# A change to a kernel

A Trainium2 kernel in Tile. Each change is traced through the code before it is run; then its result is given, and at the end why.

## The inputs

From the reference program:

~~~python
D_MODEL = 1024
BATCH = 1
SEQ = 2048
DEPTH = 1
MLA_HEADS = 8
Q_LORA_RANK = 256
KV_LORA_RANK = 256
QK_NOPE_DIM = 64
QK_ROPE_DIM = 32
V_HEAD_DIM = 64
ROPE_THETA = 10000.0
Q_BLOCK = 128
SWA_HEADS = 8
SWA_KV_HEADS = 2
SWA_HEAD_DIM = 64
WINDOW = 128
BAND_BLOCK = 128
MIX_WIDTH = MLA_HEADS * V_HEAD_DIM + SWA_HEADS * SWA_HEAD_DIM
IN_SPLITS = (Q_LORA_RANK, KV_LORA_RANK, QK_ROPE_DIM,
             SWA_HEADS * SWA_HEAD_DIM, SWA_KV_HEADS * SWA_HEAD_DIM, SWA_KV_HEADS * SWA_HEAD_DIM)
IN_WIDTH = sum(IN_SPLITS)
D_FF = 2816
CONV_WIDTH = 3
LN_EPS = 1e-5
RMS_EPS = 1e-6
DEEPNORM_ALPHA = (2.0 * DEPTH) ** 0.25
DEEPNORM_BETA = (8.0 * DEPTH) ** -0.25
NEG_BIG = -1e30
kernel_name = "hybrid_mla_swa_convffn_deepnorm"
_drawn_inputs = setup_inputs
def setup_inputs(seed: int = 0) -> dict:
    key = jax.random.key(seed)
    ks = jax.random.split(key, 20)
    f32 = jnp.float32
    def nrm(k, shape, scale):
        return jax.random.normal(k, shape, f32) * scale
    x = jax.random.normal(ks[0], (BATCH, SEQ, D_MODEL), f32)
    positions = jnp.broadcast_to(jnp.arange(SEQ, dtype=jnp.int32)[None, :], (BATCH, SEQ))
    return {
        "x": x,
        "positions": positions,
        "w_in": nrm(ks[1], (D_MODEL, IN_WIDTH), D_MODEL ** -0.5),
        "q_norm_g": 1.0 + nrm(ks[2], (Q_LORA_RANK,), 0.02),
        "w_q_b": nrm(ks[3], (Q_LORA_RANK, MLA_HEADS * (QK_NOPE_DIM + QK_ROPE_DIM)), Q_LORA_RANK ** -0.5),
        "kv_norm_g": 1.0 + nrm(ks[4], (KV_LORA_RANK,), 0.02),
        "w_kv_b": nrm(ks[5], (KV_LORA_RANK, MLA_HEADS * (QK_NOPE_DIM + V_HEAD_DIM)), KV_LORA_RANK ** -0.5),
        "swa_sinks": nrm(ks[6], (SWA_HEADS,), 0.5),
        "w_o": nrm(ks[7], (MIX_WIDTH, D_MODEL), MIX_WIDTH ** -0.5) * DEEPNORM_BETA,
        "ln1_g": 1.0 + nrm(ks[8], (D_MODEL,), 0.02),
        "ln1_b": nrm(ks[9], (D_MODEL,), 0.02),
        "w_up": nrm(ks[10], (D_MODEL, 2 * D_FF), D_MODEL ** -0.5),
        "conv_w": nrm(ks[11], (CONV_WIDTH, 1, 2 * D_FF), CONV_WIDTH ** -0.5),
        "conv_b": nrm(ks[12], (2 * D_FF,), 0.02),
        "w_down": nrm(ks[13], (D_FF, D_MODEL), D_FF ** -0.5) * DEEPNORM_BETA,
        "ln2_g": 1.0 + nrm(ks[14], (D_MODEL,), 0.02),
        "ln2_b": nrm(ks[15], (D_MODEL,), 0.02),
    }
def setup_inputs(seed=0):
    import zlib
    import numpy as np
    out = dict(_drawn_inputs(seed))
    spreads = {}
    factors = {'q_norm_g': 8.0,
     'kv_norm_g': 8.0,
     'swa_sinks': 21.689,
     'ln1_g': 2.852,
     'ln1_b': 2.734,
     'conv_b': 6.418,
     'ln2_g': 8.252,
     'ln2_b': 8.231}
    for name, (base, spread) in spreads.items():
        noise = np.random.default_rng([zlib.crc32(name.encode()), seed]).standard_normal(out[name].shape)
        drawn = base * np.exp(spread * noise) if base else spread * noise
        out[name] = __import__('jax').numpy.asarray(drawn.astype(out[name].dtype))
    for name, factor in factors.items():
        out[name] = (out[name] * factor).astype(out[name].dtype)
    return out
~~~

## The kernel

This version passes the check below. Parts that the changes do not touch are left out, as marked.

~~~python
import math
from contextlib import ExitStack
import numpy as np
import concourse.bacc as bacc
import concourse.bass as bass
import concourse.tile as tile
from concourse import mybir
from concourse.bass_utils import run_bass_kernel_spmd
from concourse.masks import make_identity
F32 = mybir.dt.float32
F32R = mybir.dt.float32r
I32 = mybir.dt.int32
# ... lines 13 to 15 left out
PSUM = bass.MemoryType.PSUM
DRAM = bass.MemoryType.DRAM
P = 128
S = 2048
D = 1024
NT = S // P
KD = D // P
# ... lines 23 to 33 left out
W = 128
DFF = 2816
NF = DFF // P
W_IN = 1312
TH = S // 2
NTH = TH // P
KH = KD // 2
NP = NF // 2
# ... lines 42 to 47 left out
PASSES = ((0, 0), (0, 1), (1, 0))
# ... lines 49 to 55 left out
class Mla:
# ... lines 57 to 59 left out
        self.pts, self.outs, self.late = {}, {}, []
# ... lines 61 to 70 left out
        self.sm = pool("a_s", 4)
        self.ptp = pool("a_pt", 6)
        self.psS = pool("aS", 2, space=PSUM)
        self.psT = pool("aT", 3, space=PSUM)
# ... lines 75 to 83 left out
    def pool_split(self, dst, t, n):
        nc = self.nc
        stg = self.sm.tile([P, 512], F32, name="stg", bufs=2)[0:n]
        sv = stg if len(dst[0].shape) == 2 else stg.rearrange("p (k q) -> p k q", k=4)
# ... lines 88 to 92 left out
        t = (ps or self.psT).tile([P, 512], F32, name="T")
# ... lines 94 to 104 left out
    def prep_k(self, h, c, ps=None):
# ... lines 106 to 116 left out
    def prep_q(self, h, c, ps=None):
# ... lines 118 to 121 left out
        t = self.psT.tile([P, 512], F32, name="T")
# ... lines 123 to 131 left out
    def values(self, h, c, g):
# ... lines 133 to 136 left out
        pt = self.pts.pop((h, c, g))
# ... lines 138 to 142 left out
    def values_out(self, h, c):
# ... lines 144 to 146 left out
        up = self.sm.tile([64, 512], F32, name="ovu", bufs=2)
# ... lines 148 to 152 left out
    def period(self, cur, prev, av, extra):
        nc = self.nc
        if cur:
# ... lines 156 to 170 left out
            sums = self.sm.tile([P, 2], F32, name="sums")
# ... lines 172 to 190 left out
        late, self.late = self.late, []
# ... lines 192 to 212 left out
    def ahead(self):
# ... lines 214 to 238 left out
        for n in range(6):
            hf = n % 2
            if n < 4:
                cs = slice(hf * 512, (hf + 1) * 512)
                src, dst = k.a["w_o"][n // 2 * P:(n // 2 + 1) * P, cs], weight_half(n // 2, cs)
            else:
                ks = slice(hf * 4, hf * 4 + 4)
                src, dst = k.mixT[hf * 512:(hf + 1) * 512, 0:P].rearrange("(k p) t -> p k t", p=P), mixed_half(ks)
# ... lines 247 to 285 left out
class Kern:
# ... lines 287 to 309 left out
    def consts(self, pool):
        nc = self.nc
        self.ident = pool.tile([P, P], F32, name="ident")
        make_identity(nc, self.ident)
        self.cw = pool.tile([P, 4, 2 * NF], F32, name="cw")
# ... lines 315 to 319 left out
    def positions(self, pool, stack, ps):
# ... lines 321 to 324 left out
        part = tmp.tile([NT, 2, P], I32, name="pos_part")
# ... lines 326 to 329 left out
        pp = ps.tile([P, 512], F32, name="T")
# ... lines 331 to 347 left out
        for _ in range(4):
# ... lines 349 to 355 left out
        stt = nc.vector.scalar_tensor_tensor
# ... lines 357 to 376 left out
    def pools(self, stack):
        return lambda name, bufs, **k: stack.enter_context(
            self.tc.tile_pool(name=name, bufs=bufs, reuse_waits="tile", **k))
# ... lines 380 to 395 left out
    def load_m(self, i):
        n = TILES[i]
        self.ms[i] = self.mio.tile([P, KD, P], F32, name="m")
        src = self.mixT[:, n * P:(n + 1) * P].rearrange("(k p) t -> p k t", p=P)
# ... lines 400 to 408 left out
    def project(self, mla, keep, heads_pool):
        nc, tc, a = self.nc, self.tc, self.a
        wide = ExitStack()
        with ExitStack() as st:
# ... lines 413 to 416 left out
            psT = pool("psT", 2, space=PSUM)
# ... lines 418 to 442 left out
                t = psT.tile([P, 512], F32, name="T")
# ... lines 444 to 450 left out
            sm = pool("p1s", 2)
            start = ExitStack()
            wst = self.pools(start)("p1w", 4)
# ... lines 454 to 466 left out
                gp = psT.tile([P, 512], F32, name="T")
# ... lines 468 to 521 left out
                t = psT.tile([P, 512], F32, name="T")
# ... lines 523 to 543 left out
                t = psT.tile([P, 512], F32, name="T")
# ... lines 545 to 554 left out
                t = psT.tile([P, 512], F32, name="T")
# ... lines 556 to 561 left out
            def heads(n):
# ... lines 563 to 590 left out
                for j in range(2):
                    hs = slice(4 * j, 4 * j + 4)
# ... lines 593 to 598 left out
            def distances(n):
# ... lines 600 to 605 left out
                nc.vector.tensor_scalar(d, pw[:, 0, 0:nk], self.pcol[:, 0, n:n + 1], 65536.0, op0=ALU.subtract, op1=ALU.mult)
                nc.vector.scalar_tensor_tensor(d, pw[:, 1, 0:nk], self.pcol[:, 1, n:n + 1], d, op0=ALU.subtract, op1=ALU.add)
# ... lines 608 to 611 left out
                if n < NT - 1:
# ... lines 613 to 615 left out
            def window_p(n, g, d):
# ... lines 617 to 621 left out
                sl = slice(lo % 4, lo % 4 + nb)
                s = st8[n, g] = big.tile([P, 4, 384], F32, name="s", bufs=2)
                mx = sm.tile([P, 4], F32, name="mx")
                for j in range(4):
# ... lines 626 to 629 left out
                    nc.vector.scalar_tensor_tensor(s[:, j, 0:nk], d, -8.0 * slope, sp[:, 0:nk], op0=ALU.mult, op1=ALU.add)
                    if j % 2:
                        nc.vector.reduce_max(mx[:, j - 1:j + 1], s[:, j - 1:j + 1, 0:nk], axis=AX.X)
                    if j == 1:
                        yield
                hs = slice(g * 4, g * 4 + 4)
                nm = sm.tile([P, 4], F32, name="nm")
                nc.vector.tensor_max(nm, mx, sink8[:, hs])
                nc.vector.tensor_scalar(nm, nm, -0.125, 1.0, op0=ALU.mult, op1=ALU.mult)
                es = sm.tile([P, 4], F32, name="es")
                nc.vector.tensor_add(es, sink[:, hs], nm)
                sums = sm.tile([P, 4], F32, name="sums")
                for j in range(4):
                    nc.scalar.activation(s[:, j, 0:nk], s[:, j, 0:nk], AF.Exp, bias=nm[:, j:j + 1], scale=0.125,
                                         accum_out=sums[:, j:j + 1])
                nc.scalar.activation(es, es, AF.Exp)
                nc.vector.tensor_add(sums, sums, es)
                rec = sm.tile([P, 4], F32, name="rec")
                nc.vector.reciprocal(rec, sums)
                for j in range(4):
                    nc.gpsimd.tensor_scalar(s[:, j, 0:nk], s[:, j, 0:nk], rec[:, j:j + 1], 1.0, op0=ALU.mult, op1=ALU.mult)
            def window_o(n):
# ... lines 652 to 654 left out
                def weights(g, b):
                    assert (f"p{g}", n) in done
                    t = psT.tile([P, 512], F32, name="T")
                    for j in range(4):
                        nc.tensor.transpose(out=t[:, j * P:(j + 1) * P], in_=st8[n, g][:, j, b * P:(b + 1) * P],
                                            identity=self.ident)
                    pT = pTs[g, b] = [sm.tile([P, 512], F32R, name=f"pT{i}", bufs=2) for i in range(2)]
                    nc.scalar.copy(pT[0], t)
                    nc.vector.tensor_sub(pT[1], t, pT[0].bitcast(F32))
                def values(g, b):
# ... lines 665 to 670 left out
                    if b == hi - lo - 1:
                        oT = sm.tile([64, 4, P], F32, name="oT", bufs=1)
                        ov = oT.rearrange("p h t -> p (h t)")
                        nc.scalar.copy(ov, ovs[g][64:128])
# ... lines 675 to 678 left out
                for i, gb in enumerate(todo):
                    weights(*gb)
                    if i > 0:
                        values(*todo[i - 1])
                    yield
                values(*todo[-1])
            gens, done = {}, set()
            def do(token, n):
                name, off = token[:2], int(token[2:] or 0)
                m = n + off + (1 if name in ("la", "sq", "sk") else -1 if name in ("wo", "p0", "p1", "ds") else 0)
                if name in ("s0", "s1", "s2"):
                    split_group(int(name[1]))
                    done.add(name)
                elif name in ("x0", "x1"):
                    if m + 2 < NT and (name, m) not in gens:
                        gens[name, m] = x_parts(m + 2, int(name[1]))
                elif m < 0 or m >= NT:
# ... lines 696 to 699 left out
                elif name in ("k0", "k1", "k2", "k3"):
                    c = int(name[1])
                    mla.prep_k(0, c, psT)
# ... lines 703 to 705 left out
                elif name == "q0":
                    mla.prep_q(0, 0, psT)
                elif name == "cl":
                    wide.close()
# ... lines 710 to 713 left out
                else:
# ... lines 715 to 717 left out
                    if next(gens[name, m], gens) is gens:
                        done.add((name, m))
# ... lines 720 to 723 left out
            with tc.manual_schedule(engines={mybir.EngineType.PE}):
                for token in SECOND:
                    if token == "ps":
                        self.positions(cst, start, psT)
# ... lines 728 to 732 left out
                start.close()
                big = pool("p1b", 2)
                for n in range(NT - 2):
                    if n == 1:
                        self.conv_columns(conv, psT)
                    for token in STEADY:
                        do(token, n)
                    if n == 0:
                        conv = self.load_conv(sm)
                for token in LAST:
                    do(token, NT - 2)
# ... lines 744 to 746 left out
    def rows_rstd(self, pool, st, tag, act=False):
# ... lines 748 to 751 left out
        nc.vector.tensor_scalar(ve, mv[:, 1:2], LN_EPS, 1.0, op0=ALU.add, op1=ALU.mult)
        y = self.rsqrt_start(pool, ve, 1, tag)
        yield
# ... lines 755 to 762 left out
    def norm(self, pool, st, r, g, b, tag, cut=D):
        nc = self.nc
        mu, rstd = yield from self.rows_rstd(pool, st, tag, cut < D)
        nb = pool.tile([P, 1], F32, name=tag + "nb")
        if cut < D:
# ... lines 768 to 772 left out
        yield
        nc.gpsimd.tensor_mul(r, r, g)
        if cut < D:
            nc.gpsimd.tensor_add(r[:, cut:], r[:, cut:], b[:, cut:])
        yield
        if cut < D:
            yield
        nc.vector.tensor_add(r[:, 0:cut], r[:, 0:cut], b[:, 0:cut])
    def norm_last(self, pool, st, r, g, b, tag, cut):
        nc = self.nc
        mu, rstd = yield from self.rows_rstd(pool, st, tag)
        nb = pool.tile([P, 1], F32, name=tag + "nb")
        nc.vector.tensor_scalar(nb, mu, rstd, -1.0, op0=ALU.mult, op1=ALU.mult)
        v, w = r[:, 0:cut], r[:, cut:]
        nc.scalar.activation(w, w, AF.Identity, scale=rstd, bias=nb)
        nc.vector.scalar_tensor_tensor(v, v, mu, g[:, 0:cut], op0=ALU.subtract, op1=ALU.mult)
        nc.gpsimd.tensor_mul(w, w, g[:, cut:])
        nc.vector.scalar_tensor_tensor(v, v, rstd, b[:, 0:cut], op0=ALU.mult, op1=ALU.add)
        nc.gpsimd.tensor_add(w, w, b[:, cut:])
# ... lines 792 to 798 stand in the diff
            pool = self.pools(stack)
            cst = pool("o_c", 1)
            sm = pool("o_s", 3)
            mp = pool("o_m", 2)
            yp = pool("o_y", 1)
            psT = pool("oT", 4, space=PSUM)
            psM = pool("oM", 4, space=PSUM)
            g1 = cst.tile([P, D], F32, name="g1")
            b1 = cst.tile([P, D], F32, name="b1")
            nc.scalar.dma_start(out=g1, in_=a["ln1_g"].unsqueeze(0).to_broadcast([P, D]))
            nc.scalar.dma_start(out=b1, in_=a["ln1_b"].unsqueeze(0).to_broadcast([P, D]))
            mhs = {0: [self.m0[:, j] for j in range(2)]}
            def split(i):
                if i < NT:
                    m = self.ms.pop(i)
                    mhs[i] = [mp.tile([P, D], F32R, name=f"mh{j}").rearrange("p (k t) -> p k t", k=KD) for j in range(2)]
                    nc.scalar.copy(mhs[i][0], m)
                    nc.vector.tensor_sub(mhs[i][1], m, mhs[i][0].bitcast(F32))
            first, late = {}, []
# ... lines 818 to 858 stand in the diff
                    o = psM.tile([P, 512], F32, name="M")
                    cs = slice(hf * 512, (hf + 1) * 512)
                    self.mm3(o, KD, lambda k, i: mh[i][:, k], lambda k, i: wo[k][:, i, cs])
                    nc.vector.scalar_tensor_tensor(r[:, cs], r[:, cs], ALPHA, o, op0=ALU.mult, op1=ALU.add)
                    nc.vector.bn_stats(out=st[:, hf], in_=r[:, cs])
                for _ in self.norm(sm, st, r, g1, b1, "n1"):
# ... lines 865 to 883 stand in the diff
        self.ops[i] = [self.op[i > 2].tile([P, KH, 512], F32R, name=f"y{i}{p}") for p in range(2)]
        for q in range(2):
            t = self.oys.pop((hf, i, q))
# ... lines 887 to 902 stand in the diff
        for i in range(4):
            src = self.a["conv_w"][i, 0] if i < 3 else self.a["conv_b"]
            self.nc.sync.dma_start(out=stg[:, i], in_=src.rearrange("(t p) -> t p", p=P))
        return stg
    def conv_columns(self, stg, ps):
        nc = self.nc
        t = ps.tile([P, 512], F32, name="T")
        for i in range(4):
# ... lines 911 to 928 stand in the diff
            with tc.manual_schedule(engines=None):
                tail = self.up_products(ep, psU)
                opsB.close()
# ... lines 932 to 938 stand in the diff
        self.braw[i, k] = t
    def split_b(self, i, k):
        nc = self.nc
        r = self.braw.pop((i, k))
# ... lines 943 to 950 stand in the diff
        nc.scalar.copy(t[:, 0], v)
# ... lines 952 to 1088 stand in the diff
                araw[u] = ap.tile([P, NP, P], F32, name="araw")
                nc.sync.dma_start(out=araw[u], in_=self.hS[self.DOWN[i][0], p // 4, p % 4])
        def split_a(u):
            if u >= len(units):
                return
            i, p = units[u]
            t = araw.pop(u)
            if p == 3 and self.DOWN[i][0] in patch:
                nc.scalar.copy(t[:, :, P - 1:P], patch[self.DOWN[i][0]].unsqueeze(2))
# ... lines 1098 to 1134 stand in the diff
            rows = self.out[0, n * P:(n + 1) * P]
            st = self.stats(sm, "n2")
            for q in range(2):
                nc.vector.bn_stats(out=st[:, q], in_=acc[:, q * 512:(q + 1) * 512])
            if p == 7 and r == 0:
                cut = 768
                yield from self.norm_last(sm, st, acc, g2, b2, "n2", cut)
                nc.sync.dma_start(out=rows[:, 0:cut], in_=acc[:, 0:cut])
                nc.scalar.dma_start(out=rows[:, cut:], in_=acc[:, cut:])
                return
# ... lines 1145 to 1150 stand in the diff
            if u == 8:
                nc.sync.dma_start(out=g2, in_=a["ln2_g"].unsqueeze(0).to_broadcast([P, D]))
                nc.sync.dma_start(out=b2, in_=a["ln2_b"].unsqueeze(0).to_broadcast([P, D]))
            split_a(u + 1)
            norms = [it for it in norms if next(it, norms) is not norms]
            d = psD.tile([P, 512], F32, name="D")
            for k in range(NP):
                for x, (l, r) in enumerate(PASSES):
                    nc.tensor.matmul(d, lhsT=As[u][l][:, k], rhs=self.Bs[i, k][:, r], start=(k == 0 and x == 0),
                                     stop=(k == NP - 1 and x == 2))
            del As[u]
            if i < 6:
                for k in {1: (0, 1), 2: (2, 3), 3: (4, 5), 4: (6, 7), 5: (8, 9), 6: (10,)}.get(p, ()):
                    self.split_b(i + 1, k)
                for k in {0: (0, 1), 1: (2, 3), 2: (4, 5), 3: (6, 7), 4: (8, 9), 5: (10,)}.get(p, ()):
                    self.load_b(i + 1, k)
            for r, c, neg in self.DOWN[i][2]:
                v = accs[p, r][:, c * 512:(c + 1) * 512]
                if (p, r, c) in begun:
                    (nc.vector.tensor_sub if neg else nc.vector.tensor_add)(v, v, d)
# ... lines 1171 to 1178 stand in the diff
    def run(self):
        with ExitStack() as st:
            pool = self.top = self.pools(st)
            cst = pool("cst", 1)
            dr = st.enter_context(self.tc.tile_pool(name="scratch", bufs=1, space=DRAM))
            self.qkv = dr.tile([H, S, 256], F32, name="qkv")
            self.mixT = dr.tile([D, S], F32, name="mixT")
# ... lines 1186 to 1191 stand in the diff
            self.ffn()
INS = ["x", "positions", "w_in", "q_norm_g", "w_q_b", "kv_norm_g", "w_kv_b", "swa_sinks", "w_o", "ln1_g", "ln1_b",
       "w_up", "conv_w", "conv_b", "w_down", "ln2_g", "ln2_b"]
def build(arrays):
    nc = bacc.Bacc("TRN2", target_bir_lowering=False, num_devices=1, dynamic_dma_scratch_size=1024)
    aps = {}
    for name in INS:
        v = arrays[name]
        aps[name] = nc.dram_tensor(f"in_{name}", v.shape, mybir.dt.from_np(v.dtype), kind="ExternalInput").ap()
    out = nc.dram_tensor("out", (1, S, D), F32, kind="ExternalOutput").ap()
# ... lines 1202 to 1204 left out
def kernel(**inputs):
    arrays = {name: np.ascontiguousarray(inputs[name]) for name in INS}
    nc = build(arrays)
    r = run_bass_kernel_spmd(nc, [{f"in_{k}": v for k, v in arrays.items()}], core_ids=[0])
    return r.results[0]["out"]
~~~

## The check

Each version is built for the chip and then run in the instruction-level simulator with its race detector on. The run must end, and the outputs must be finite and agree with the reference within bounds. A version can fail by a data race, a semaphore race, a deadlock, NaN or inf, wrong values, a read of memory that it has not written, or a refusal by the build. The simulator fills memory that was never written with NaN and refuses most reads of bytes that still belong to an earlier tile. Tile gives a tile its slot at its first write; tiles of one tag take their slots in the order in which the code first writes them, while other ready work may be reordered; a deadlock over slots is found when the kernel is built.

## Change 1, to the kernel above

~~~diff
--- before.py
+++ after.py
@@ -792,7 +792,7 @@
     def out_proj(self):
         nc, tc, a, wo = self.nc, self.tc, self.a, self.wo
         with ExitStack() as stack:
-            self.wst = self.top("w_st", 1)
+            self.open_weights()
             self.opsA = ExitStack()
             self.op = [self.pools(self.opsA)("y_a", 1)]
             self.ops = [None] * 7
@@ -818,41 +818,22 @@
             self.oys, self.raws = {}, []
             self.pieces = [(hf, i, q) for hf in range(2) for i in range(7) for q in range(2)]
             def combine(n, y):
-                hf, r, j = n // 8, n % 8 // 4, n % 4
-                ps = []
-                for q in range(2):
-                    t = psT.tile([P, 512], F32, name="T")
-                    for i in range(4):
-                        k = q * 4 + i
-                        nc.tensor.transpose(out=t[:, i * P:(i + 1) * P], in_=y[:, k * P:(k + 1) * P], identity=self.ident)
-                    ps.append(t)
                 sv = lambda name: yp.tile([P, 512], F32, name=name)
-                if r == 0:
-                    a11, a12 = sv("a11"), sv("a12")
-                    nc.scalar.copy(a11, ps[0])
-                    nc.scalar.copy(a12, ps[1])
-                    first[hf, j] = a11, a12
-                    put = {0: a11, 1: a12}
+                ps = [psT.tile([P, 512], F32, name="T") for _ in range(2)]
+                if n % 8 // 4 == 0:
+                    first[n % 4] = sv("a11"), sv("a12")
+                    self.combine(n, y, ps, *first[n % 4])
                 else:
-                    a11, a12 = first.pop((hf, j))
-                    c21, a22, s1, s2 = [sv(v) for v in ("c21", "a22", "s1", "s2")]
-                    s3, s4 = c21, a12
-                    nc.scalar.copy(c21, ps[0])
-                    nc.scalar.copy(a22, ps[1])
-                    nc.vector.tensor_add(s1, ps[1], c21)
-                    nc.gpsimd.tensor_tensor(s3, a11, c21, op=ALU.subtract)
-                    nc.vector.tensor_sub(s2, s1, a11)
-                    nc.gpsimd.tensor_tensor(s4, a12, s2, op=ALU.subtract)
-                    put = {2: s2, 3: s1, 4: s3, 5: a22, 6: s4}
-                for i, v in put.items():
-                    nc.sync.dma_start(out=self.yS[hf, i, :, :, j * P:(j + 1) * P], in_=v.rearrange("p (k t) -> p k t", k=KH))
+                    self.combine(n, y, ps, *first.pop(n % 4), *[sv(v) for v in ("c21", "a22", "s1", "s2")])
             for i, n in enumerate(TILES):
                 ts = slice(n * P, (n + 1) * P)
                 split(i + 1)
+                if i == NT - 2:
+                    self.first_weights()
                 if i + 2 < NT:
                     self.load_m(i + 2)
                 mh = mhs.pop(i)
-                r = yp.tile([P, D], F32, name="yt", bufs=3)
+                r = self.staging() if i >= NT - 2 else yp.tile([P, D], F32, name="yt", bufs=3)
                 st = self.stats(sm, "n1")
                 nc.scalar.dma_start(out=r, in_=a["x"][0, ts, :])
                 for hf in range(2):
@@ -865,19 +846,59 @@
                     pass
                 nc.sync.dma_start(out=self.y[ts, :], in_=r)
                 late.append((n, r))
-                if i > 0:
+                if i > 1:
                     combine(*late.pop(0))
                 if 10 <= i < 13:
                     self.load_ops(2)
                     self.split_op(0, i - 10)
-            combine(*late.pop(0))
-            self.load_ops(3)
-            for f in (0, NP):
-                self.load_w(f)
+                if i == 11:
+                    for m in range(2):
+                        self.load_w(m, 0)
+                        self.load_w(m, 1)
+            self.late = late
+            self.load_ops(2)
+    def combine(self, n, y, ps, a11, a12, c21=None, a22=None, s1=None, s2=None):
+        nc = self.nc
+        hf, j = n // 8, n % 4
+        for q in range(2):
+            for i in range(4):
+                k = q * 4 + i
+                nc.tensor.transpose(out=ps[q][:, i * P:(i + 1) * P], in_=y[:, k * P:(k + 1) * P], identity=self.ident)
+        if c21 is None:
+            nc.scalar.copy(a11, ps[0])
+            nc.scalar.copy(a12, ps[1])
+            put = {0: a11, 1: a12}
+        else:
+            nc.scalar.copy(c21, ps[0])
+            nc.scalar.copy(a22, ps[1])
+            nc.vector.tensor_add(s1, ps[1], c21)
+            nc.vector.tensor_sub(c21, a11, c21)
+            nc.vector.tensor_sub(s2, s1, a11)
+            nc.vector.tensor_sub(a12, a12, s2)
+            put = {2: s2, 3: a22, 4: c21, 5: s1, 6: a12}
+        for i, v in put.items():
+            nc.sync.dma_start(out=self.yS[hf, i, :, :, j * P:(j + 1) * P], in_=v.rearrange("p (k t) -> p k t", k=KH))
+    OFF = (0, 2, 3, 5, 6, 8, 11)
+    UNITS = 5
+    def open_weights(self):
+        w = self.wst = self.top("w_st", 1)
+        self.FS = [f for i in range(NP) for f in (i, i + NP)] * 2
+        self.prods = {7 * n + o: (n, s) for n in range(2 * NF) for s, o in enumerate(self.OFF)}
+        self.rank = {t: i for i, t in enumerate(sorted(self.prods))}
+        self.r = [[w.tile([P, 2, 512], F32, name=f"r{q}{m}") for m in range(2)] for q in range(2)]
+        self.u = [w.tile([P, 2, 512], F32R, name=f"u{i}") for i in range(3)]
+        self.Tt = [w.tile([P, 2, 512], F32, name="T0")]
+        self.hb = w.tile([P, 2, NF], F32, name="hb")
+    def more_weights(self, pool):
+        self.up = pool
+        self.u += [pool.tile([P, 2, 512], F32R, name=f"u{i}") for i in range(3, self.UNITS)]
+        self.Tt += [pool.tile([P, 2, 512], F32, name="T1"), pool.tile([P, 512], F32, name="T2")]
+    def staging(self):
+        return self.wst.tile([P, D], F32, name="oy", bufs=4)
     def load_ops(self, n):
-        for _ in range(n):
+        for _ in range(min(n, len(self.pieces))):
             hf, i, q = v = self.pieces.pop(0)
-            self.oys[v] = self.wst.tile([P, D], F32, name="oy", bufs=3).rearrange("p (k t) -> p k t", k=2)
+            self.oys[v] = self.staging().rearrange("p (k t) -> p k t", k=2)
             self.nc.sync.dma_start(out=self.oys[v], in_=self.yS[hf, i, :, 2 * q:2 * q + 2])
     def split_op(self, hf, i):
         nc = self.nc
@@ -887,16 +908,48 @@
             hi, lo = [v[:, 2 * q:2 * q + 2] for v in self.ops[i]]
             nc.scalar.copy(hi, t)
             nc.vector.tensor_sub(lo, t, hi.bitcast(F32))
-    def load_w(self, f):
-        raw = []
+    def load_w(self, n, q):
         src = self.a["w_up"].rearrange("(k p) c -> p k c", p=P)
-        for q in range(2):
-            t = self.wst.tile([P, 2, KH, P], F32, name="raw", bufs=4)
-            for g in range(2):
-                c0 = (f + g * NF) * P
-                self.nc.sync.dma_start(out=t[:, g], in_=src[:, q * KH:(q + 1) * KH, c0:c0 + P])
-            raw.append(t.rearrange("p g k c -> p g (k c)"))
-        self.raws.append(raw)
+        for g in range(2):
+            if n < NF or q or not g:
+                c0 = (self.FS[n] + g * NF) * P
+                self.nc.sync.dma_start(out=self.r[q][n % 2][:, g].rearrange("p (k c) -> p k c", k=KH),
+                                       in_=src[:, q * KH:(q + 1) * KH, c0:c0 + P])
+    def sum_of(self, n, i):
+        if i == 3:
+            return self.Tt[2]
+        return self.Tt[n % 2 if i == 1 else 0 if i == 2 else 1][:, 0 if i == 1 else 1]
+    def make_sum(self, n, i):
+        nc = self.nc
+        v = self.sum_of(n, i)
+        if n < NF:
+            (b11, b12), (b21, b22) = [[self.r[q][n % 2][:, g] for g in range(2)] for q in range(2)]
+            t1, t2 = (self.sum_of(n, i - 1), None) if i == 2 else (None, self.sum_of(n, 2))
+            x, y = ((b12, b11), (b22, t1), (b22, b12), (t2, b21))[i - 1]
+            nc.vector.tensor_sub(v, x, y)
+            nc.sync.dma_start(out=self.tS[n, i - 1], in_=v)
+    def fetch_sum(self, n, i):
+        if NF <= n < 2 * NF:
+            self.nc.sync.dma_start(out=self.sum_of(n, i), in_=self.tS[n - NF, i - 1])
+    def unit(self, t, part):
+        if t not in self.prods:
+            return
+        nc = self.nc
+        n, s = self.prods[t]
+        w = self.u[self.rank[t] % self.UNITS]
+        v = (self.r[0][n % 2][:, 0], self.r[1][n % 2][:, 0], None, None, None, None, self.r[1][n % 2][:, 1])[s]
+        if v is None:
+            v = self.sum_of(n, {2: 2, 3: 4, 4: 3, 5: 1}[s])
+        if part == 0:
+            nc.scalar.copy(w[:, 0], v)
+        else:
+            nc.vector.tensor_sub(w[:, 1], v, w[:, 0].bitcast(F32))
+    def first_weights(self):
+        for i in (1, 2):
+            self.make_sum(0, i)
+        for t in self.OFF[:3]:
+            self.unit(t, 0)
+            self.unit(t, 1)
     def load_conv(self, pool):
         stg = pool.tile([P, 2, 384], F32, name="pw", bufs=1).rearrange("p a b -> p (a b)")[0:2 * NF, 0:512]
         stg = stg.rearrange("p (i c) -> p i c", i=4)
@@ -911,18 +964,18 @@
             nc.tensor.transpose(out=t[:, i * P:i * P + 2 * NF], in_=stg[:, i], identity=self.ident[0:2 * NF, 0:2 * NF])
         nc.vector.tensor_copy(self.cw, t.rearrange("p (i c) -> p i c", i=4)[:, :, 0:2 * NF])
     DOWN = ((1, ((0, 0, 0),), ((1, 0, 0), (1, 1, 1))),
-            (4, ((1, 1, 0),), ((0, 0, 1), (0, 1, 0))),
             (0, ((0, 0, 0), (1, 1, 0)), ((0, 0, 0), (1, 1, 0))),
             (2, ((0, 1, 0), (1, 1, 1)), ((0, 1, 0), (1, 1, 0))),
             (3, ((1, 0, 0), (0, 0, 1)), ((0, 0, 0), (1, 0, 0))),
             (5, ((0, 0, 0), (0, 1, 0)), ((1, 1, 0),)),
+            (4, ((1, 1, 0),), ((0, 0, 1), (0, 1, 0))),
             (6, ((1, 0, 0), (1, 1, 0)), ((0, 0, 0),)))
     def ffn(self):
         nc, tc, a = self.nc, self.tc, self.a
         with ExitStack() as weights, ExitStack() as down, ExitStack() as psD_stack:
             ups, opsB, psU_stack = ExitStack(), ExitStack(), ExitStack()
             self.op.append(self.pools(opsB)("y_b", 1))
-            self.wp = self.pools(weights)("u_w", 1, side="right")
+            self.more_weights(self.pools(weights)("u_w", 1, side="right"))
             ep = self.pools(ups)("u_e", 1, side="right")
             psU = self.pools(psU_stack)("U", 2, space=PSUM)
             self.braw, self.Bs = {}, {}
@@ -932,7 +985,7 @@
                 self.opsA.close()
                 self.down_products(self.pools(down), ups, psU_stack, self.pools(psD_stack), tail)
     def load_b(self, i, k):
-        t = self.wst.tile([P, 2, 512], F32, name="oy", bufs=3)
+        t = self.staging().rearrange("p (a c) -> p a c", a=2)
         for q, (r, c, _) in enumerate(self.DOWN[i][1]):
             row = (r * NP + k) * P
             self.nc.sync.dma_start(out=t[:, q], in_=self.a["w_down"][row:row + P, c * 512:(c + 1) * 512])
@@ -943,8 +996,10 @@
         if i % 2:
             t = self.bp.tile([P, 2, 512], F32R, name="B")
         else:
-            name, bufs = ("raw", 4) if k < 4 else ("T", 2) if k < 6 else ("u", 5)
-            t = (self.wst if k < 4 else self.wp).tile([P, 2, 512], F32R, name=name, bufs=bufs)
+            last = sorted(self.rank)[-5:]
+            u = [self.u[self.rank[t] % self.UNITS] for t in last]
+            v = ("r00", "r01", "r10", u[0], "T0", "T1", u[1], u[2], "r11", u[3], u[4])[k]
+            t = (self.up if v == "T1" else self.wst).tile([P, 2, 512], F32R, name=v) if isinstance(v, str) else v
         v = r[:, 0]
         if len(self.DOWN[i][1]) > 1:
             (nc.vector.tensor_sub if self.DOWN[i][1][1][2] else nc.vector.tensor_add)(v, v, r[:, 1])
@@ -952,137 +1007,145 @@
         nc.vector.tensor_sub(t[:, 1], v, t[:, 0].bitcast(F32))
         self.Bs[i, k] = t
     def up_products(self, ep, psU):
-        nc, wp, cw = self.nc, self.wp, self.cw
-        FS = [f for i in range(NP) for f in (i, i + NP)]
-        steps = [(hf, n, s) for hf in range(2) for n in range(NF) for s in range(7)]
-        BANKS = (("X", 1), ("Y", 1), ("X", 0), ("W", 1), ("X", 0), ("Z", 1), ("W", 0))
-        AHEAD = 4
+        nc, cw = self.nc, self.cw
+        N = 2 * NF
+        END = 7 * (N - 1) + self.OFF[-1]
+        BANKS = (("X", 1), ("Y", 1), ("X", 0), ("Z", 1), ("X", 0), ("W", 1), ("W", 0))
         hr = [ep.tile([P, HW], F32, name=f"hr{g}") for g in range(2)]
         edge = ep.tile([P, NF, 2, 2], F32, name="edge")
         for v in hr:
             nc.gpsimd.memset(v[:, 0:2], 0.0)
             nc.gpsimd.memset(v[:, HW - 2:HW], 0.0)
-        self.hb = self.wst.tile([P, 2, NF], F32, name="hb")
-        T, units, hs, bk = {}, {}, {}, {}
+        bk, ev, cgs, hs = {}, {}, {}, {}
         lo_t, hi_t = slice(2, 514), slice(514, 1026)
-        def sums(b):
-            r = self.raws.pop(0)
-            t = [wp.tile([P, 2, 512], F32, name="T", bufs=2) for _ in range(2)]
-            sub = nc.vector.tensor_sub
-            sub(t[0][:, 0], r[0][:, 1], r[0][:, 0])
-            sub(t[0][:, 1], r[1][:, 1], t[0][:, 0])
-            sub(t[1][:, 0], r[1][:, 1], r[0][:, 1])
-            sub(t[1][:, 1], t[0][:, 1], r[1][:, 0])
-            T[b] = [r[0][:, 0], r[1][:, 0], t[0][:, 1], t[0][:, 0], t[1][:, 0], t[1][:, 1], r[1][:, 1]]
-        def unit(g):
-            b, s = divmod(g, 7)
-            if g < len(steps):
-                if s == 0:
-                    sums(b)
-                w = units[g] = wp.tile([P, 2, 512], F32R, name="u", bufs=5)
-                nc.scalar.copy(w[:, 0], T[b][s])
-                nc.vector.tensor_sub(w[:, 1], T[b][s], w[:, 0].bitcast(F32))
-        def copy_out(name, bank):
-            v = ep.tile([P, 512], F32, name=name)
-            nc.scalar.copy(v, bank)
-            return v
-        def center(hf, f, g):
+        t1, t2 = slice(1, 513), slice(513, 1025)
+        def copy_out(n, name, bufs=1):
+            v = ev[n, name] = ep.tile([P, 512], F32, name=name, bufs=bufs)
+            nc.scalar.copy(v, bk[n, "X"])
+        def center(n, g):
+            hf, f = n // NF, self.FS[n]
             if hf:
                 nc.scalar.copy(hr[g][:, 0:2], edge[:, f, g])
             c = g * NF + f
-            o = ep.tile([P, TH + 1], F32, name="cg" if g == 0 else "h", bufs=1 if g == 0 else 2)
+            o = ep.tile([P, TH + 1], F32, name="cg" if g == 0 else "h", bufs=2 if g == 0 else 3)
+            (cgs if g == 0 else hs)[n] = o
             nc.scalar.activation(o, hr[g][:, 1:TH + 2], AF.Identity, scale=cw[:, 1, c:c + 1], bias=cw[:, 3, c:c + 1])
             if hf == 0:
                 nc.scalar.copy(edge[:, f, g], hr[g][:, TH:TH + 2])
-            return o
-        def taps(f, g, o):
-            c = g * NF + f
-            stt = nc.vector.scalar_tensor_tensor
-            stt(o, hr[g][:, 0:TH + 1], cw[:, 0, c:c + 1], o, op0=ALU.mult, op1=ALU.add)
-            stt(o, hr[g][:, 2:TH + 3], cw[:, 2, c:c + 1], o, op0=ALU.mult, op1=ALU.add)
-        def epilogue(hf, n, bk):
-            f = FS[n]
-            s1 = copy_out("s1", bk["X"])
-            yield
-            nc.vector.tensor_add(hr[0][:, lo_t], s1, bk["Y"])
-            yield
-            u2 = copy_out("U2", bk["X"])
-            yield
-            yield
-            u3 = copy_out("U3", bk["X"])
-            nc.vector.tensor_add(hr[1][:, hi_t], u3, bk["W"])
-            yield
-            nc.vector.tensor_sub(hr[0][:, hi_t], u3, bk["Z"])
-            cg = center(hf, f, 0)
-            yield
-            taps(f, 0, cg)
-            nc.vector.tensor_add(hr[1][:, lo_t], u2, bk["W"])
-            yield
-            h = hs[n % 2] = center(hf, f, 1)
-            nc.scalar.activation(cg, cg, AF.Gelu)
-            yield
-            taps(f, 1, h)
-            yield
-            nc.vector.tensor_mul(h, h, cg)
+        def tap(n, g, i):
+            c = g * NF + self.FS[n]
+            o = hs[n] if g else cgs[n]
+            nc.vector.scalar_tensor_tensor(o, hr[g][:, i:TH + 1 + i], cw[:, i, c:c + 1], o, op0=ALU.mult, op1=ALU.add)
+        def keep_column(n):
+            hf, f = n // NF, self.FS[n]
             col = 0 if hf else 512
-            nc.scalar.copy(self.hb[:, hf, f:f + 1], h[:, col:col + 1])
-            yield
-            if n % 2:
-                a, b = hs[0], hs[1]
-                t1, t2 = slice(1, 513), slice(513, 1025)
-                out = [(2, a[:, t1]), (3, b[:, t2])]
-                for i, op, v, w in ((0, nc.vector.tensor_add, a[:, t1], b[:, t2]), (1, nc.vector.tensor_add, a[:, t2], b[:, t2]),
-                                    (4, nc.vector.tensor_add, a[:, t1], b[:, t1]), (5, nc.vector.tensor_sub, a[:, t2], a[:, t1]),
-                                    (6, nc.vector.tensor_sub, b[:, t1], b[:, t2])):
-                    o = ep.tile([P, 512], F32, name="gs", bufs=3)
-                    op(o, v, w)
-                    out.append((i, o))
-                    while out:
-                        i, v = out.pop(0)
-                        nc.sync.dma_start(out=self.hS[i, hf, :, :, n // 2, :].rearrange("j p t -> p j t"),
-                                          in_=v.rearrange("p (j t) -> p j t", j=4))
-        for g in range(AHEAD):
-            unit(g)
-        live = []
-        for g, (hf, n, s) in enumerate(steps):
-            if s == 1:
-                live.append(epilogue(hf, n, bk))
-            live = [it for it in live if next(it, live) is not live]
-            unit(g + AHEAD)
-            if s == 3 and g + 14 < len(steps):
-                self.load_w(FS[(n + 2) % NF])
-            if g < 4:
-                self.split_op(0, g + 3)
-                self.load_ops((2, 2, 1, 0)[g])
-            t = g - 7 * (NF - 1)
-            if t == 0:
-                self.load_ops(3)
-            if 2 <= t < 9:
-                self.split_op(1, t - 2)
-                self.load_ops(min(2, len(self.pieces)))
-            if hf == 1 and n == NF - 1:
-                for k in {3: (0, 1), 4: (2, 3), 5: (4, 5), 6: (6, 7)}.get(s, ()):
-                    self.split_b(0, k)
-                for k in {1: (0, 1, 2), 3: (3, 4), 4: (5, 6), 5: (7, 8), 6: (9, 10)}.get(s, ()):
-                    self.load_b(0, k)
-            if s == 0:
-                bk = {}
-            bank, new = BANKS[s]
-            if new:
-                bk[bank] = psU.tile([P, 512], F32, name=bank)
-            w, o = units.pop(g), self.ops[s]
-            for k in range(KH):
-                for i, (l, r) in enumerate(PASSES):
-                    nc.tensor.matmul(bk[bank], lhsT=w[:, l, k * P:(k + 1) * P], rhs=o[r][:, k],
-                                     start=bool(new) and k == 0 and i == 0, stop=k == KH - 1 and i == 2,
-                                     skip_group_check=True)
-        return live
+            nc.scalar.copy(self.hb[:, hf, f:f + 1], hs[n][:, col:col + 1])
+        def put(n, i, v):
+            nc.sync.dma_start(out=self.hS[i, n // NF, :, :, n % NF // 2, :].rearrange("j p t -> p j t"),
+                              in_=v.rearrange("p (j t) -> p j t", j=4))
+        def sums(n, i):
+            if n % 2 == 0:
+                return
+            a, b = hs[n - 1], hs[n]
+            if i == 0:
+                put(n, 2, a[:, t1])
+                put(n, 3, b[:, t2])
+            k, op, v, w = ((0, ALU.add, a[:, t1], b[:, t2]), (1, ALU.add, a[:, t2], b[:, t2]), (4, ALU.add, a[:, t1], b[:, t1]),
+                           (5, ALU.subtract, a[:, t2], a[:, t1]), (6, ALU.subtract, b[:, t1], b[:, t2]))[i]
+            o = ep.tile([P, 512], F32, name="gs", bufs=4)
+            nc.vector.tensor_tensor(o, v, w, op=op)
+            put(n, k, o)
+        def add(g, cols, n, name, bank, op=nc.vector.tensor_add):
+            op(hr[g][:, cols], ev[n, name], bk[n, bank])
+        FIRST = {1: lambda n: copy_out(n, "s1"), 4: lambda n: copy_out(n, "U2", 2), 7: lambda n: copy_out(n, "U3"),
+                 6: lambda n: add(0, lo_t, n, "s1", "Y"), 8: lambda n: add(0, hi_t, n, "U3", "Z", nc.vector.tensor_sub),
+                 9: lambda n: add(1, hi_t, n, "U3", "W"), 12: lambda n: add(1, lo_t, n, "U2", "W")}
+        SUMS = {-3: 1, -2: 2, -1: 3, 0: 4}
+        FETCH = ((-6, 2), (-4, 4), (-3, 1), (-3, 3))
+        REST = {9: lambda n: center(n, 0), 10: lambda n: tap(n, 0, 0), 11: lambda n: tap(n, 0, 2),
+                12: lambda n: nc.scalar.activation(cgs[n], cgs[n], AF.Gelu), 13: lambda n: center(n, 1),
+                14: lambda n: tap(n, 1, 0), 15: lambda n: tap(n, 1, 2),
+                16: lambda n: nc.vector.tensor_mul(hs[n], hs[n], cgs[n]), 17: keep_column}
+        GS = {17: 0, 19: 1, 20: 2, 24: 3, 26: 4}
+        def due(table, t):
+            for o in table:
+                n, m = divmod(t - o, 7)
+                if m == 0 and 0 <= n < N:
+                    yield o, n
+        def steps(t):
+            for o, n in due(FIRST, t):
+                FIRST[o](n)
+            for o, n in due(SUMS, t):
+                if (n, o) not in ((0, -3), (0, -2)):
+                    self.make_sum(n, SUMS[o])
+            for o, i in FETCH:
+                n, m = divmod(t - o, 7)
+                if m == 0:
+                    self.fetch_sum(n, i)
+            for o, n in due((-14, -5), t):
+                if n > 1:
+                    self.load_w(n, o == -5)
+            if t + 4 > self.OFF[2]:
+                self.unit(t + 4, 0)
+            if t + 3 > self.OFF[2]:
+                self.unit(t + 3, 1)
+            for o, n in due(REST, t):
+                REST[o](n)
+            for o, n in due(GS, t):
+                sums(n, GS[o])
+        def finish_rows(t):
+            if t == 7:
+                v = self.late_a = ep.tile([P, TH + 1], F32, name="h", bufs=3)
+                n, y = self.late.pop(0)
+                ps = [psU.tile([P, 512], F32, name=b) for b in "YZ"]
+                self.combine(n, y, ps, v[:, 0:512], v[:, 512:1024])
+            if t == 10:
+                v = self.late_a
+                n, y = self.late.pop(0)
+                ps = [psU.tile([P, 512], F32, name=b) for b in "YZ"]
+                c21, s1, s2 = [ep.tile([P, 512], F32, name="gs", bufs=4) for _ in range(3)]
+                self.combine(n, y, ps, v[:, 0:512], v[:, 512:1024], c21, y[:, 0:512], s1, s2)
+        for t in range(END + 1):
+            steps(t)
+            finish_rows(t)
+            for i, at in ((3, 1), (4, 3), (5, 5), (6, 8)):
+                if t == at:
+                    self.split_op(0, i)
+                    self.load_ops(2 if i < 6 else 0)
+            h = t - 7 * (NF - 1)
+            if h == 0:
+                self.load_ops(4)
+            if h - 2 in self.OFF:
+                self.split_op(1, self.OFF.index(h - 2))
+                self.load_ops(2)
+            e = t - 7 * (N - 1)
+            for k in {1: (0,), 2: (1,), 3: (2,), 5: (3,), 6: (4,), 7: (5,), 8: (6,), 9: (7,), 10: (8,), 11: (9,)}.get(e, ()):
+                self.split_b(0, k)
+            for k in {0: (0, 1, 2, 3), 1: (4,), 2: (5,), 3: (6,), 5: (7,), 6: (8,), 7: (9,), 8: (10,)}.get(e, ()):
+                self.load_b(0, k)
+            if t in self.prods:
+                n, s = self.prods[t]
+                bank, new = BANKS[s]
+                if new:
+                    bk[n, bank] = psU.tile([P, 512], F32, name=bank)
+                w, o = self.u[self.rank[t] % self.UNITS], self.ops[s]
+                for k in range(KH):
+                    for i, (l, r) in enumerate(PASSES):
+                        nc.tensor.matmul(bk[n, bank], lhsT=w[:, l, k * P:(k + 1) * P], rhs=o[r][:, k],
+                                         start=bool(new) and k == 0 and i == 0, stop=k == KH - 1 and i == 2,
+                                         skip_group_check=True)
+        def tail():
+            for t in range(END + 1, 7 * (N - 1) + max(GS) + 1):
+                steps(t)
+                yield
+        return tail()
     def down_products(self, pool, ups, psU_stack, psum, tail):
         nc, a = self.nc, self.a
         ap = pool("d_a", 2)
         self.bp = pool("d_b", NP)
+        yps = [pool("d_y", 1)]
         units = [(i, p) for i in range(7) for p in range(8)]
-        araw, As = {}, {}
+        araw, As, patch = {}, {}, {}
         def load_a(u):
             if u < len(units):
                 i, p = units[u]
@@ -1098,37 +1161,30 @@
             As[u] = [ap.tile([P, NP, P], F32R, name=f"a{q}") for q in range(2)]
             nc.scalar.copy(As[u][0], t)
             nc.vector.tensor_sub(As[u][1], t, As[u][0].bitcast(F32))
-        load_a(0)
-        load_a(1)
-        split_a(0)
-        for k in (8, 9, 10):
-            self.split_b(0, k)
-        while tail:
-            tail = [it for it in tail if next(it, tail) is not tail]
-        sv, hc = [[self.hb[:, w, q * NP:(q + 1) * NP] for q in range(2)] for w in range(2)]
-        pt = self.wst.tile([P, 5, NP], F32, name="patch")
-        patch = {}
-        for q, (i, u, v, op) in enumerate(((0, sv[0], hc[1], ALU.add), (1, hc[0], hc[1], ALU.add), (3, hc[1], None, None),
-                                           (5, hc[0], sv[0], ALU.subtract), (6, sv[1], hc[1], ALU.subtract))):
-            patch[i] = pt[:, q]
-            if v is None:
-                nc.gpsimd.tensor_copy(pt[:, q], u)
-            else:
-                nc.gpsimd.tensor_tensor(pt[:, q], u, v, op=op)
-        ups.close()
-        psU_stack.close()
-        yp = pool("d_y", 1)
-        sm = pool("d_m", 2)
-        psD = psum("D", 8, space=PSUM)
+        def patches():
+            sv, hc = [[self.hb[:, w, q * NP:(q + 1) * NP] for q in range(2)] for w in range(2)]
+            pt = self.wst.tile([P, 5, NP], F32, name="patch")
+            for q, (i, u, v, op) in enumerate(((0, sv[0], hc[1], ALU.add), (1, hc[0], hc[1], ALU.add), (3, hc[1], None, None),
+                                               (5, hc[0], sv[0], ALU.subtract), (6, sv[1], hc[1], ALU.subtract))):
+                patch[i] = pt[:, q]
+                if v is None:
+                    nc.gpsimd.tensor_copy(pt[:, q], u)
+                else:
+                    nc.gpsimd.tensor_tensor(pt[:, q], u, v, op=op)
         accs, begun, norms = {}, set(), []
         def load_acc(p):
             for r in range(2):
                 n = p // 4 * 8 + r * 4 + p % 4
-                accs[p, r] = yp.tile([P, D], F32, name=f"acc{n}")
+                accs[p, r] = yps[p // 4].tile([P, D], F32, name=f"acc{n}")
                 nc.sync.dma_start(out=accs[p, r], in_=self.y[n * P:(n + 1) * P, :])
+        load_a(0)
+        load_a(1)
         load_acc(0)
-        g2 = yp.tile([P, D], F32, name="g2")
-        b2 = yp.tile([P, D], F32, name="b2")
+        split_a(0)
+        self.split_b(0, 10)
+        next(tail)
+        psU_stack.close()
+        psD = psum("D", 8, space=PSUM)
         def finish(p, r):
             acc = accs[p, r]
             n = p // 4 * 8 + r * 4 + p % 4
@@ -1145,6 +1201,16 @@
             yield from self.norm(sm, st, acc, g2, b2, "n2")
             nc.sync.dma_start(out=rows, in_=acc)
         for u, (i, p) in enumerate(units):
+            if u < 2:
+                for _ in range((8, 99)[u]):
+                    next(tail, None)
+            if u == 2:
+                patches()
+                ups.close()
+                yps.append(pool("d_z", 1))
+                sm = pool("d_m", 2)
+                g2 = yps[1].tile([P, D], F32, name="g2")
+                b2 = yps[1].tile([P, D], F32, name="b2")
             load_a(u + 2)
             if i == 0 and p < 7:
                 load_acc(p + 1)
@@ -1171,8 +1237,8 @@
                 else:
                     begun.add((p, r, c))
                     nc.vector.scalar_tensor_tensor(v, v, ALPHA, d, op0=ALU.mult, op1=ALU.subtract if neg else ALU.add)
-            if i >= 5:
-                norms.append(finish(p, 1 if i == 5 else 0))
+            if i in (4, 6):
+                norms.append(finish(p, 1 if i == 4 else 0))
                 norms = [it for it in norms if next(it, norms) is not norms]
         while norms:
             norms = [it for it in norms if next(it, norms) is not norms]
@@ -1186,6 +1252,7 @@
             self.y = dr.tile([S, D], F32, name="y")
             self.yS = dr.tile([2, 7, P, KH, 512], F32, name="yS")
             self.hS = dr.tile([7, 2, 4, P, NP, P], F32, name="hS")
+            self.tS = dr.tile([NF, 4, P, 512], F32, name="tS")
             self.prow = dr.tile([2, S], F32, name="prow")
             self.consts(cst)
             self.mixing()
~~~

### Trace

1. The diff in order.
 - `out_proj` opens `w_st` through `open_weights`, which makes `r{q}{m}`, `u0..u2`, `T0` and `hb`. `first_weights` runs at i == 14. The last two `yt` tiles become `oy` tiles (4 slots). `combine` now lags by two tiles, and the last two rows go to `self.late`.
 - `combine` becomes a method, and products 3 and 5 change places (a22 and s1).
 - New names are `OFF`, `prods`, `rank`, `more_weights`, `staging`, `load_w(n, q)`, `sum_of`, `make_sum`, `fetch_sum`, `unit` and `first_weights`. They touch `Tt[0..2]` and DRAM `tS`.
 - `DOWN` is reordered. `split_b` reuses the tags `r00`, `r01`, `r10`, `r11`, `T0`, `T1` and the `u` tiles.
 - `up_products` becomes a timetable over `t`, with PSUM tags X, Y, Z and W, `finish_rows` and a tail.
 - `down_products` moves the patches, the pools and `finish`. `run` adds `tS`.

2. Does the swap of products 3 and 5 keep the algebra? `make_sum` takes 1 as b12-b11, 2 as b22-T1, 3 as b22-b12 and 4 as T2-b21. `unit` maps `{2: 2, 3: 4, 4: 3, 5: 1}`. Product 3 is then T4 with a22 in bank Z, 4 is T3 with a11-c21 in X, 5 is T1 with s1 in W, and 6 is b22 with a12-s2 in W. The removed table had the same pairs under the old numbers. The formulas agree.

3. Are banks read at the right moments? `steps(t)` runs before the product of t. For n = 0, X is written at 0, 3 and 6 and copied at 1, 4 and 7. Y is written at 2 and read at 6. Z is written at 5 and read at 8. W is written at 8, read at 9 (U3+W), added to at 11 and read at 12. Every read falls between the right products.

4. The lag in `combine`: at i = 2 the list holds three and pops tile 0, so at iteration i tile i-2 goes. `yt` has 3 slots, and tile i+3 is written after the combine at i+2. `a11` had one slot before as well, so pairs were likely adjacent. `load_ops` at i = 10 reads product 0, which needs only r == 0 tiles; by then `combine` has got to position 8. The order in `TILES` is left out. Given pairs and the former lag, position 8 is the r == 0 member of its pair, so nothing visible opens a hole.

5. The `oy` slots. Six tiles are loaded and split at i = 10..12. Two hold rows 14 and 15, and `load_ops(2)` fills the remaining two. At t = 1 `split_op(0, 3)` frees two before `load_ops(2)` takes two, and likewise at 3 and 5, which makes 14 pieces for half 0. The rows end at t = 7 and t = 10. At h = 0 four are loaded, then each split frees two. For `load_b`, four are loaded at e = 0, and from e = 1 on one split precedes each load. No cycle arises.

6. The `u` ring of 5. In the steady part one product is issued per t, because the residues of `OFF` mod 7 are 0, 2, 3, 5, 6, 1, 4. `unit(t+4, 0)` overwrites the slot of rank-5, whose product was issued at t-1 or earlier. At the end the last five products are 305, 306, 307, 309 and 312. `split_b(0, 3)` at t = 306 takes the tile of 305. The ring holds.

7. Tags taken over by `split_b`. `r10` is taken at t = 304 and its last reader, `unit(305, 1)`, is at 302. `r11` is taken at 311 and last read at 309. `T0` is taken at 307 and last read at 301. `T1` is taken at 308 and last read at 306. Each old tile has finished by then.

8. Timetable of the sums, middle trip n = 10: sum 1 at t = 67, sum 2 at 68, sum 3 at 69, sum 4 at 70. The units read sum 2 at 69 and 70, sum 4 at 71 and 72, sum 3 at 72 and 73, sum 1 at 74 and 75. Each write precedes its readers, and each earlier value has been read by then (sum 3 of n = 9 at 65 and 66).

9. First trip, n = 0: who makes each sum? `first_weights` runs `for i in (1, 2): self.make_sum(0, i)`, which gives sums 1 and 2. Sum 4 comes from offset 0, at t = 0. Sum 3 has offset -1, and `n, m = divmod(t - o, 7)` gives n = 0 and m = 0 only at t = -1. The loop is `for t in range(END + 1):` and its first t is 0. There t - o is 1, so m is 1 and nothing is yielded.

10. Could another line make sum 3 for n = 0? `make_sum` is called only in `first_weights` and in `steps`. `steps` is called from this loop and from the tail, which starts at 313. `fetch_sum` acts only for `NF <= n`. The exclusion `((0, -3), (0, -2))` leaves (0, -1) to the table, yet the table never reaches it.

11. Who reads it? `sum_of(0, 3)` is `self.Tt[2]`, the tile `T2` that `more_weights` makes. Product 4 of n = 0 is at t = 6, so `unit(6, 0)` runs at t = 2 with `nc.scalar.copy(w[:, 0], v)`, v being `T2`. The first write to `T2` is `make_sum(1, 3)` at t = 6. At t = 2 and t = 3 (`tensor_sub` of the low part) the tile has had no write at all. Scheduling cannot mend this, since the read comes earlier in the code than any write.

12. The same hole in DRAM: `self.tS[n, i - 1]` at [0, 2] is never written, and `fetch_sum(22, 3)` at t = 151 reads it. That read comes later than the one in step 11.

13. Remaining places. `finish_rows` takes Y and Z at t = 7 and 10. With two slots each, Y0 was read at 6 and Z0 is read at 8, so the second pair finds free slots. `y[:, 0:512]` as a22 is written after the transposes read y. The subtractions moved from GPSIMD to the Vector engine use SBUF operands there. `add` takes one PSUM and one SBUF input, which the Trainium skill's PSUM page allows.

14. Forecast: the swap, the rings and the slots hold on paper. The third weight sum of the first block is never formed, and the ScalarE copy at t = 2 reads `T2` with no earlier write. This is certain on every schedule and precedes the `tS` read. If the bytes were let through as NaN, the product would carry them on, but a read of never-written memory is what is met first.

Verdict before the run: it reads memory that it has not written, or goes out of bounds (chance of passing: 3 in 100).

### Result

The version read memory that it had not written, or went out of bounds.

~~~text
RuntimeError: Attempt to read data for sbuf tensor T2_17721 (id: 2491) accessed memory that's potentially conflicting with
  - kT1_15987 (line 102, 
~~~

## Trying a fix

Steps 9 to 11 found this fault. The tensor `T2_17721` in the message is `self.Tt[2]`, read unwritten; `kT1_15987`, at line 102, is the older tile its bytes conflict with, and there the message is cut. The entry left empty in `tS` is step 12.

~~~diff
--- before.py
+++ after.py
@@ -1106,4 +1106,5 @@
                 c21, s1, s2 = [ep.tile([P, 512], F32, name="gs", bufs=4) for _ in range(3)]
                 self.combine(n, y, ps, v[:, 0:512], v[:, 512:1024], c21, y[:, 0:512], s1, s2)
+        self.make_sum(0, 3)
         for t in range(END + 1):
             steps(t)
~~~

`make_sum(0, 3)` now writes `T2` before `unit(6, 0)` reads it at t = 2, and fills `tS[0, 2]` for the fetch at t = 151. It reads `r01`'s counterpart for trip 0, `r00`, and `r10` before `load_w(2, 0)` overwrites `r00` at t = 0; `T2` is next written at t = 6, after its reads. No tile is added. The remaining risk is a fault later in the timetable or tail that the early stop hid. Chance of passing: 88 in 100.

The patched version passed the check.

The pass confirms that the missing sum was the fault and that nothing later in the timetable or tail fails the check; the patched version was not run on a chip. The patch cures it: the line computes the value and fills `tS`. It gives up no part of the change and adds only the computation that was missing. The same call right after `self.more_weights(...)` in `ffn` would be another place, not tried.

## Why change 1 failed

The rule is the check's own: most reads of bytes that a tile has not written are refused, and a tile gets its slot only at its first write. Before the change, `sums(b)` formed all four sums of a block together, in the `unit` call that began the block; for block 0 that call came from `for g in range(AHEAD)`, before the main loop.

A chip would be harmed too (not run): by the code, leftover bytes would be multiplied into block 0 in the first half, and unwritten DRAM into the same block in the second.

The trace in hindsight. The forecast was right, and steps 9 to 12 decided it; their numbers recount correctly.

Step 13 gives a wrong reason for Y, though its conclusion holds: "Y0 was read at 6 and Z0 is read at 8, so the second pair finds free slots". Y0's slot goes to block 1's Y at t = 9, so the pair at t = 10 takes the Y slot of the t = 7 pair, whose copies come earlier in the code. For Z the statement holds.

Step 4 rests on the left-out `TILES`; its "position 8" argument is partly a guess. The pass of the patched version settles that doubt and the slot doubts of steps 5 to 7 for the simulator.

To carry over. When straight-line production is turned into an offset timetable, list every entry of every block whose time, block start plus offset, falls before the loop's first t, and find the prologue line that does its work, because the loop from t = 0 silently skips it. Here the offset -14 of `load_w` reaches block 1 as well as block 0.
